# A change to a kernel

A Trainium2 kernel in raw Bass. Each change is traced through the code before it is run; then its result is given, and at the end why.

## The inputs

From the reference program:

~~~python
D_MODEL = 1024
BATCH = 1
SEQ = 512
DEPTH = 2
HEAD_DIM = 64
N_HEADS = D_MODEL // HEAD_DIM
BRANCH_WIDTH = N_HEADS * HEAD_DIM
N_MIXERS = 2
DILATED_PAIRS = ((128, 1), (512, 4), (2048, 16))
N_DIL_GROUPS = len(DILATED_PAIRS)
T5_BUCKETS = 32
T5_MAX_DISTANCE = 1024
GRID_W = 64
NA_ROWS = 8
NA_COLS = 16
NA_COL_BLOCK = 16
NA_SLAB = NA_COL_BLOCK + NA_COLS
RMS_EPS = 1e-6
NEG_INF = -1e30
N_A_LAYERS = (DEPTH + N_MIXERS - 1) // N_MIXERS
N_B_LAYERS = DEPTH // N_MIXERS
A_IN_COLS = N_DIL_GROUPS * 3 * BRANCH_WIDTH + BRANCH_WIDTH
B_IN_COLS = 4 * BRANCH_WIDTH
DEPTH_2 = 1
RWKV_HEADS = 8
RWKV_HEAD_DIM = 64
RWKV_WIDTH = RWKV_HEADS * RWKV_HEAD_DIM
DECAY_LORA = 64
ICLR_LORA = 64
GN_EPS = 64e-5
ATT_HEADS = 8
ATT_HEAD_DIM = 64
ATT_WIDTH = ATT_HEADS * ATT_HEAD_DIM
KV_LATENT = 128
IDX_HEADS = 8
IDX_HEAD_DIM = 64
TOPK_MAX = 256
Q_BLOCK = 128
NUM_BUCKETS = 32
MAX_DISTANCE = 128
NORM_EPS = 1e-6
N_SHIFT = 3 * RWKV_WIDTH + DECAY_LORA + ICLR_LORA
def setup_inputs(seed=0):
    out = dict(first_inputs(seed))
    for name, value in second_inputs(seed + 1).items():
        if name != "x":
            out[name + "_2"] = value
    return out
def setup_inputs(seed=0):
    import zlib
    import numpy as np
    out = dict(_drawn_inputs(seed))
    spreads = {}
    factors = {'norm_gain': 8.0,
     'a_q_gain': 8.0,
     'a_k_gain': 8.0,
     't5_bias': 8.0,
     'b_q_gain': 8.0,
     'b_k_gain': 8.0,
     'b_rpb': 7.016,
     'ada_b_2': 5.012,
     'norm_g_2': 4.584,
     'w2_2': 7.31,
     'a0_2': 2.811,
     'k_k_2': 49.984,
     'k_a_2': 4.95,
     'lnx_g_2': 64.0,
     'lnx_b_2': 200.0,
     'kv_norm_g_2': 24.944,
     'w_uk_2': 3.067,
     'rel_bias_2': 42.914,
     'w0_2': 3.783}
    for name, (base, spread) in spreads.items():
        noise = np.random.default_rng([zlib.crc32(name.encode()), seed]).standard_normal(out[name].shape)
        drawn = base * np.exp(spread * noise) if base else spread * noise
        out[name] = __import__('jax').numpy.asarray(drawn.astype(out[name].dtype))
    for name, factor in factors.items():
        out[name] = (out[name] * factor).astype(out[name].dtype)
    return out
~~~

## The kernel

This version passes the check below. Parts that the changes do not touch are left out, as marked.

~~~python
from contextlib import ExitStack
import numpy as np
import concourse.bass as bass
from concourse import mybir
F32 = mybir.dt.float32
F32R = mybir.dt.float32r
ALU = mybir.AluOpType
ACT = mybir.ActivationFunctionType
P = 128
SEQ = 512
D = 1024
KT = D // P
HEADS = 16
HD = 64
PAIRS = HEADS // 2
EPS = 1e-6
MODS = 3 * KT
ADA_SLOTS = 3
RING = 3
PRE = 2
ZU = 4
# ... lines 22 to 34 left out
CH = 64
LINE = 16
NCH = SEQ // CH
# ... lines 38 to 107 left out
    T.held = []
    nc.all_engine_barrier()
def col(tile, k):
    return tile[:, k:k + 1]
def stage_in(nc, T, I, next_src):
    with ExitStack() as ctx:
        sb = lambda n, s: ctx.enter_context(nc.sbuf_tensor(n, s, F32))
        sem = lambda n: T.sem(n)
        ps_t = ctx.enter_context(nc.psum_tensor("si_turn", [P, 4, 512], F32))
        ps_rows = ctx.enter_context(nc.psum_tensor("si_rows", [P, 2, 512], F32))
        ps_ss = ctx.enter_context(nc.psum_tensor("si_ss", [P, 512], F32))
# ... lines 119 to 129 left out
        s_sq, s_ss, s_ln, s_eps = sem("si_sq"), sem("si_ss"), sem("si_ln"), sem("si_eps")
        sq = sb("si_sq_x", [P, KT, SEQ])
# ... lines 132 to 135 left out
        s_wh, s_wl = [sem(f"si_w_high{j}") for j in range(PRE)], sem("si_w_low")
# ... lines 137 to 256 left out
def idle_products(nc, T, out, count):
    for _ in range(count):
        nc.tensor.matmul(out, T.pair_ones_r, T.pair_ones_r, start=True, stop=True)
# ... lines 260 to 266 left out
def first_two(pe, nc, outs, high, low, T, s_hh, s_low, done):
    matmul = nc.tensor.matmul
    idle_products(nc, T, outs[0][:, 0:P], 10)
    for k in range(KT):
        pe.wait_ge(s_hh, k + 1)
        for out, wh, wl in zip(outs, high, low):
            matmul(out, wl[:, k, :], T.HH[:, k, :], start=(k == 0), stop=False)
            matmul(out, wh[:, k, :], T.HH[:, k, :], start=False, stop=False)
    for k in range(KT):
        pe.wait_ge(s_low, k + 1)
        for out, wh in zip(outs, high):
            mm = matmul(out, wh[:, k, :], T.HL[:, k, :], start=False, stop=(k == KT - 1))
            if k == KT - 1:
                mm.then_inc(done, 1)
RAW_LOW = 2
def attention_layer(nc, T, I, L):
    G = L.groups
    NQK = 2 * G
# ... lines 285 to 290 left out
    EARLY = 2
    ROWS = 4
# ... lines 293 to 297 left out
    X, Y, HH, HL = L.x, L.y, T.HH, T.HL
# ... lines 299 to 314 left out
    place = {b: n for n, b in enumerate(order)}
    slot0 = T.slot0
    T.slot0 = (slot0 + N_RING) % RING
# ... lines 318 to 332 left out
    def slot_of(b):
        if b[0] == "v":
            return RING + b[2]
        return (slot0 + b[1] + (N_RING if b[0] == "next" else 0)) % RING
# ... lines 337 to 351 left out
    with ExitStack() as ctx:
        sb = lambda n, s: ctx.enter_context(nc.sbuf_tensor(f"{name}_{n}", s, F32))
        pb = lambda n, s: ctx.enter_context(nc.psum_tensor(f"{name}_{n}", s, F32))
        rb = lambda n, s: ctx.enter_context(nc.sbuf_tensor(f"{name}_{n}", s, F32R))
        sem = lambda n: T.sem(f"{name}_{n}")
        raw = sb("w_raw", [P, RAW, KT, P])
        wh, wl = T.wh, T.wl
# ... lines 359 to 363 left out
        sq = sb("sq", [P, 2, SEQ])
        sqh, sql = rb("sq_high", [P, SEQ]), rb("sq_low", [P, SEQ])
        gtmp = sq[:, 0, :]
        rn = sb("rn", [P, SEQ])
        bias = sb("bias", [P, L.bias_heads, L.bias_cols])
# ... lines 369 to 378 left out
        if L.masked:
# ... lines 380 to 387 left out
            cvec, cact, adab = sb("cvec", [P, KT]), sb("cact", [P, KT]), sb("adab", [P, MODS])
            ps_mod = pb("mod", [P, 512])
            s_cin, s_ce, s_c, s_mod = sem("c_in"), sem("c_exp"), sem("c_step"), sem("mod")
            s_ada = [sem(f"ada{i}") for i in range(ADA_SLOTS)]
        ps_proj = pb("proj", [P, 2, 512])
        ps_s = pb("scores", [P, L.score_banks, 512])
        ps_pt = pb("turned", [P, 2, 512])
        ps_ss = pb("ss", [P, 512])
# ... lines 396 to 401 left out
        s_wh, s_wl = sem("w_high"), sem("w_low")
        s_hh, s_yh = sem("h_high"), sem("y_high")
        s_yl = sem("y_low")
        s_bias = [sem(f"bias{i}") for i in range(L.bias_heads)]
        s_bm = sem("bias_masked")
        s_nsq, s_nss, s_nln, s_nr, s_ht = sem("nsq"), sem("nss"), sem("nln"), sem("nr"), sem("ht")
        s_low = sem("h_low")
        s_g, s_acc = sem("gains_ready"), sem("squares_added")
        s_proj, s_pf = sem("projected"), sem("proj_free")
        s_sq, s_ss, s_ln, s_r = sem("squared"), sem("sum_sq"), sem("ln"), sem("r")
        s_sqh, s_sql = sem("sq_high"), sem("sq_low")
        s_ge, s_gl, s_gs = sem("gate_exp"), sem("gate_ln"), sem("gate_step")
        s_Sh = sem("shared_bank_half")
        s_S, s_l1, s_l2 = sem("scores_ready"), sem("peak_a"), sem("logits_ready")
        s_exp = sem("probs_ready")
        s_Ta, s_Tb, s_pa, s_pbk = sem("turned_a"), sem("turned_b"), sem("pt_a"), sem("pt_b")
# ... lines 418 to 423 stand in the diff
        in_slot = [[u for u in range(UNITS) if L.at[u] == s] for s in range(SLOTS)]
        block = ctx.enter_context(nc.Block())
        @block.sync
        def _(sp):
# ... lines 428 to 431 left out
            with nc.allow_non_contiguous_dma(reason="per-feature gains, once"):
                for half in range(2):
                    for n, (src, gi) in enumerate(L.gain_src):
                        sp.dma_start(gains[half * HD:(half + 1) * HD, n:n + 1], src(gi)).then_inc(s_small, 16)
            if L.masked:
                sp.dma_start(T.band[:, :], I["k_band"]).then_inc(s_band, 16)
                with nc.allow_non_contiguous_dma(reason="per-feature vectors, once"):
                    for dst, src, k in ((cvec, I["c_2"][0], KT), (adab, I["ada_b_2"][0], MODS)):
                        sp.dma_start(dst[:, :], src.rearrange("(k p) -> p k", p=P)).then_inc(s_cin, 16)
            for n in range(RAW, len(order)):
                sp.wait_ge(s_wl, n - RAW + 1)
                load(n)
        @block.tensor
        def _(pe):
            def sum_squares(p, u):
                n = NQK * p + u
                pe.wait_ge(s_sql, n + 1)
                if n:
                    pe.wait_ge(s_ln, n)
# ... lines 451 to 539 left out
            def out_product(m, k):
                b = ("ring", NR * PAIRS + m)
                i = slot_of(b)
                if k == 0:
                    pe.wait_ge(s_wl, place[b] + 1)
# ... lines 545 to 547 left out
                        pe.wait_ge(s_xn, m - 1)
                if m < EARLY:
                    pe.wait_ge(s_yl, k + 1)
                mm = split_product(nc, ps_proj[:, m % 2, :], wh[:, i, k, :], wl[:, i, k, :], HH[:, k, :], HL[:, k, :],
# ... lines 552 to 557 stand in the diff
            def modulate(n):
                if n == 0:
                    pe.wait_ge(s_as, MODS)
                mm = nc.tensor.matmul(ps_mod[:, n:n + 1], ada_sum[:, n // KT, n % KT * P:(n % KT + 1) * P],
                                      T.ones[:, 0:1], start=True, stop=True)
                if n == MODS - 1:
                    mm.then_inc(s_mod, 1)
            def raw_two():
                outs = [(proj_bank(u), slot_of(("ring", u))) for u in range(2)]
                for k in range(KT):
                    if k == KT - 1:
                        pe.wait_ge(s_last_row, 2)
                    for out, i in outs:
                        nc.tensor.matmul(out, wl[:, i, k, :], HH[:, k, :], start=(k == 0), stop=False)
                        mm = nc.tensor.matmul(out, wh[:, i, k, :], HH[:, k, :], start=False, stop=False)
                    mm.then_inc(s_high_used, 1)
                    if k == 1:
                        pe.wait_ge(s_sum, 1)
                        nc.tensor.matmul(ps_ss[:, :], T.ones, T.rn[:, :], start=True, stop=True).then_inc(s_row_ss, 1)
                for k in range(KT):
                    if k >= RAW_LOW:
                        pe.wait_ge(s_raw_low, k - RAW_LOW + 1)
                    for out, i in outs:
                        mm = nc.tensor.matmul(out, wh[:, i, k, :], HL[:, k, :], start=False, stop=(k == KT - 1))
                        if k == KT - 1:
                            mm.then_inc(s_proj, 1)
                    if k < KT - 1:
                        mm.then_inc(s_low_used, 1)
# ... lines 586 to 588 left out
            def a_steps():
                for t in range(STEPS + 1):
# ... lines 591 to 593 left out
                    for half in range(2):
                        slot = 2 * r + half
# ... lines 596 to 627 left out
                a_steps()
            for k in range(KT - 2, KT):
                early_out(k)
            for m in range(KT):
# ... lines 632 to 643 stand in the diff
                act.dma_start((raw_bias if L.masked else bias)[:, head % L.bias_heads, :], L.bias_ap(head))\
                    .then_inc(s_bias[head % L.bias_heads], 16)
            def split_high(b):
                n = place[b]
                act.wait_ge(s_w[n % RAW], 16 * (n // RAW + 1))
                wait_slot_free(act, b)
                nc.scalar.activation(high(slot_of(b)), raw[:, n % RAW, :, :], ACT.Copy).then_inc(s_wh, 1)
            nc.scalar.activation(sq[:, 0, :], X[:, KT - 1, :], ACT.Square).then_inc(s_last_sq, 1)
            nc.scalar.activation(Y[:, KT - 1, :], X[:, KT - 1, :], ACT.Copy, scale=col(ngain, KT - 1)).then_inc(s_last_row, 1)
            act.wait_ge(s_last_row, 1)
            nc.scalar.activation(HH[:, KT - 1, :], Y[:, KT - 1, :], ACT.Copy).then_inc(s_last_row, 1)
            act.wait_ge(s_row_ss, 1)
            nc.scalar.activation(T.rn[:, :], ps_ss[:, :], ACT.Ln, scale=1.0 / D, bias=T.eps[:, 0:1]).then_inc(s_row_ln, 1)
            act.wait_ge(s_row_ln, 1)
            nc.scalar.activation(T.rn[:, :], T.rn[:, :], ACT.Exp, scale=-0.5).then_inc(s_row_r, 1)
            for b in order[:RING - PRE]:
                split_high(b)
            for k in range(KT):
                act.wait_ge(s_ht, k + 1)
                act.wait_ge(s_high_used, k + 1)
                nc.scalar.activation(HH[:, k, :], Y[:, k, :], ACT.Copy).then_inc(s_hh, 1)
# ... lines 665 to 702 left out
            def exps(t, h):
# ... lines 704 to 711 left out
                nc.scalar.activation(into[:, h, 0:n], logits[:, h, 0:n], ACT.Exp, scale=-1.0,
                                     bias=col(peak, 2 * h + 1), accum_out=col(total, h)).then_inc(s_exp, 1)
# ... lines 714 to 750 left out
            def a_steps():
                for t in range(STEPS + 1):
                    p, r = divmod(t, ROWS)
                    for half in range(2):
                        slot = 2 * r + half
# ... lines 756 to 766 left out
            def b_steps():
                for t in range(STEPS + 1):
# ... lines 769 to 780 left out
                    elif t < STEPS:
                        y_high(2 * r)
                        if r < ROWS - 1:
                            y_high(2 * r + 1)
                    if t and ADA_SLOTS + t - 1 < MODS:
                        act.wait_ge(s_as, t)
                        load_ada(ADA_SLOTS + t - 1)
            if L.masked:
                b_steps()
# ... lines 790 to 796 stand in the diff
                if m == 0:
                    act.wait_ge(s_pf, UNITS * PAIRS)
# ... lines 799 to 808 stand in the diff
                n = place[b]
                pool.wait_ge(s_wh, n + 1)
                nc.gpsimd.tensor_tensor(low(slot_of(b)), raw[:, n % RAW, :, :], high(slot_of(b)),
                                        ALU.subtract).then_inc(s_wl, 1)
            def mask(head):
# ... lines 814 to 817 left out
                for c0, w, r0, m0 in L.mask_plan:
                    nc.gpsimd.tensor_tensor(bias[:, head % L.bias_heads, c0:c0 + w], raw_bias[:, head % L.bias_heads, r0:r0 + w],
                                            T.band[:, m0:m0 + w], ALU.add).then_inc(s_bm, 1)
            for b in order[:RING - PRE]:
                split_low(b)
            def after_unit(p, u):
                if u < NQK:
                    n = NQK * p + u
                    pool.wait_ge(s_sqh, n + 1)
                    nc.gpsimd.tensor_tensor(sql[:, :], sq[:, u % 2, :], sqh[:, :], ALU.subtract).then_inc(s_sql, 1)
# ... lines 828 to 840 left out
                        if head < HEADS:
                            mask(head)
            for k in range(KT):
                pool.wait_ge(s_yh, k + 1)
# ... lines 845 to 850 stand in the diff
                dve.wait_ge(s_proj, u + 1)
                nc.vector.tensor_tensor(proj_bank(u), proj_bank(u), T.rn[:, :], ALU.mult).then_inc(s_scaled, 1)
            dve.wait_ge(s_last_sq, 1)
            nc.vector.tensor_tensor(T.rn[:, :], T.rn[:, :], sq[:, 0, :], ALU.add).then_inc(s_sum, 1)
            for k in range(RAW_LOW, KT):
                if k == KT - 1:
                    dve.wait_ge(s_last_row, 2)
                nc.vector.tensor_tensor(HL[:, k, :], Y[:, k, :], HH[:, k, :], ALU.subtract).then_inc(s_raw_low, 1)
            dve.wait_ge(s_raw_low, KT - RAW_LOW)
            dve.wait_ge(s_row_r, 1)
            for k in range(KT):
                nc.vector.tensor_tensor(Y[:, k, :], Y[:, k, :], T.rn[:, :], ALU.mult).then_inc(s_ht, 1)
            for k in range(KT):
                if k == 2:
                    scale_unit(0)
                dve.wait_ge(s_hh, k + 1)
                if k < KT - 1:
                    dve.wait_ge(s_low_used, k + 1)
                else:
                    dve.wait_ge(s_proj, 2)
                nc.vector.tensor_tensor(HL[:, k, :], Y[:, k, :], HH[:, k, :], ALU.subtract).then_inc(s_low, 1)
            scale_unit(1)
            dve.wait_ge(s_small, 16 * 2 * NQK)
            for n in range(0, NQK, 2):
                nc.vector.tensor_scalar(col(gains, n), col(gains, n), HD ** -0.5, None, ALU.mult).then_inc(s_g, 1)
# ... lines 876 to 985 left out
            def add_ada(n):
# ... lines 987 to 991 left out
                else:
                    dve.wait_ge(s_as, n - 2)
                    nc.vector.scalar_tensor_tensor(out=into, in0=rows, scalar=col(cact, n // 3), in1=into,
                                                   op0=ALU.mult, op1=ALU.add).then_inc(s_as, 1)
            def b_steps():
                for t in range(STEPS + 1):
# ... lines 998 to 1010 left out
                    if t < MODS:
                        add_ada(t)
                    if p < PAIRS - 1 and r == ROWS - 1:
# ... lines 1014 to 1016 left out
            if L.masked:
                b_steps()
            else:
# ... lines 1020 to 1026 stand in the diff
                nc.vector.tensor_tensor(out, i0, i1, ALU.add).then_inc(s_xn, 1)
                if 2 <= m < KT - 1:
                    add_square(nc, dve, T, sq, s_nsq, s_acc, m - 1)
                if m == KT - 2:
                    add_square(nc, dve, T, sq, s_nsq, s_acc, m)
def layer_a_space(T, I):
    L = Space()
    L.w_in, L.x, L.index = "a_w_in", T.X0, 0
    width = HEADS * HD
    L.w_cols = lambda i, p: ((i // 2 * 3 + i % 2) * width if i < 6 else 9 * width if i == 6
                             else ((i - 7) * 3 + 2) * width) + p * P
    return L
def dilated_attention(nc, T, I, L):
    NQK, GATE, V0, VT = 6, 6, 7, 12
    UNITS, NR, VB, RAW = 13, 8, 2, 3
    EARLY, ROWS = 5, 4
    STEPS = PAIRS * ROWS
    VW = 3 * P
    WIN, BIAS = 256, 6 * P
# ... lines 1046 to 1053 left out
    X, Y, HH, HL = T.X0, T.Y, T.HH, T.HL
# ... lines 1055 to 1083 left out
    place = {b: n for n, b in enumerate(order)}
    LATE_BLOCK = {0: ("ring", OUT0 + 5), 1: ("ring", OUT0 + 6), 2: ("ring", OUT0 + 7), 5: ("next", 0), 6: ("next", 1)}
    slot0 = T.slot0
    T.slot0 = (slot0 + ring_no(N_RING)) % RING
# ... lines 1088 to 1093 left out
        elif b[1] in IN_V:
# ... lines 1095 to 1101 left out
    def slot_of(b):
        if b[0] == "v":
            return RING + b[2]
        if b[0] == "ring" and b[1] in IN_V:
            return RING + IN_V.index(b[1])
        return (slot0 + (ring_no(N_RING) + b[1] if b[0] == "next" else ring_no(b[1]))) % RING
# ... lines 1108 to 1130 left out
    with ExitStack() as ctx:
        sb = lambda n, s: ctx.enter_context(nc.sbuf_tensor(f"a_{n}", s, F32))
        pb = lambda n, s: ctx.enter_context(nc.psum_tensor(f"a_{n}", s, F32))
        rb = lambda n, s: ctx.enter_context(nc.sbuf_tensor(f"a_{n}", s, F32R))
        sem = lambda n: T.sem(f"a_{n}")
        raw = sb("w_raw", [P, RAW, KT, P])
        wh, wl = T.wh, T.wl
# ... lines 1138 to 1142 left out
        sq = sb("sq", [P, 2, SEQ])
        sqh, sql = rb("sq_high", [P, SEQ]), rb("sq_low", [P, SEQ])
        gtmp = sq[:, 0, :]
        rn = sb("rn", [P, SEQ])
        bias = sb("bias", [P, 2, BIAS])
# ... lines 1148 to 1155 left out
        ps_proj = pb("proj", [P, 2, 512])
# ... lines 1157 to 1159 left out
        ps_ss = pb("ss", [P, 512])
# ... lines 1161 to 1167 left out
        s_wh, s_wl = sem("w_high"), sem("w_low")
        s_hh, s_yh, s_yl, s_ht, s_low = sem("h_high"), sem("y_high"), sem("y_low"), sem("ht"), sem("h_low")
        s_bias, s_neg = [sem(f"bias{h}") for h in range(2)], sem("bias_edges")
        s_nsq, s_nss, s_nln, s_nr = sem("nsq"), sem("nss"), sem("nln"), sem("nr")
        s_g, s_acc = sem("gains_ready"), sem("squares_added")
        s_proj, s_pf = sem("projected"), sem("proj_free")
        s_sq, s_ss, s_ln, s_r = sem("squared"), sem("sum_sq"), sem("ln"), sem("r")
# ... lines 1175 to 1182 left out
        s_free, s_gained, s_raw_high, s_raw_low = (
            sem(n) for n in ("rows_free", "rows_gained", "raw_rows_high", "raw_rows_low"))
# ... lines 1185 to 1346 left out
            def split_high(b):
                n = place[b]
                act.wait_ge(s_w[n % RAW], 16 * (n // RAW + 1))
                wait_slot_free(act, b)
                nc.scalar.activation(high(slot_of(b)), raw[:, n % RAW, :, :], ACT.Copy).then_inc(s_wh, 1)
# ... lines 1352 to 1622 left out
    L = Space()
    L.name, L.index, L.groups = "b", 1, 1
    L.w_in, L.w_out = "b_w_in", "b_w_out"
    L.x, L.y, L.x_out = T.Y, T.X0, T.X0
    L.raw, L.v_after, L.turn_v = 3, [], True
    L.score_banks, L.bank_per_head = 2, True
    width = HEADS * HD
    L.w_cols = lambda i, p: (0, 1, 3, 2)[i] * width + p * P
    L.gain_src = [(lambda g: I["b_q_gain"][0].rearrange("(d o) -> d o", o=1), 0),
                  (lambda g: I["b_k_gain"][0].rearrange("(d o) -> d o", o=1), 0)]
    L.at = [0, 2, 4, 6, 7]
    L.masked = True
    L.squares_at = [(2, 5), (3, 4)]
    L.head_banks = [0, 1, 2, 3, 0]
    L.bias_cols, L.raw_cols, L.max_cols = B_MASK, 256, 256
    L.bias_heads, L.bias_at = 4, 0
# ... lines 1639 to 1642 left out
    L.score_plan = [[(h, h, c0, 0, k0, w, c0 + w == 256) for k0, c0, w in pieces(r) for h in range(2)] for r in range(4)]
    L.bias_plan = [[((0, 1), (0, 0), 256, 0, s0)] for s0 in seg0]
    L.act_chunks = lambda h, n: 0 if h else n
    L.turn_at = lambda h, c: (h, c * P)
    L.o_at = lambda t: (t % 2, 384)
    L.chunks = [[(r, 0), ((r + 1) % 4, 0)] for r in range(4)]
    L.mask_plan = [(c0, 256, 0, c0) for c0 in (0, 256, 512)]
    L.bias_ap = lambda h: bass.AP(tensor=I["scr_b"].tensor, offset=h * 8 * B_Y * 8 + HD,
                                  ap=[[8, 16], [B_Y * 8, 8], [1, 256]])
# ... lines 1652 to 1655 left out
    L.reorder = reorder
    return L
class Ring:
    def __init__(self, nc, T, name, tile, blocks, first=PRE):
# ... lines 1660 to 1677 left out
C_SHIFTED = 13
TILE0 = dict(pr=0, pk=4, pv=8, wdad=12, q=13, ckv=17, qi=18, ki=22)
C_INDEX = 17
C_TILES = 23
# ... lines 1682 to 1685 left out
S_RAW = 3
# ... lines 1687 to 1689 left out
def modulated_projections(nc, T, I):
    X, HH, HL = T.X0, T.HH, T.HL
    with ExitStack() as ctx:
        sb = lambda n, s: ctx.enter_context(nc.sbuf_tensor(f"m_{n}", s, F32))
        pb = lambda n, s: ctx.enter_context(nc.psum_tensor(f"m_{n}", s, F32))
        sem = lambda n: T.sem(f"m_{n}")
        rb = lambda n, s: ctx.enter_context(nc.sbuf_tensor(f"m_{n}", s, F32R))
        wt = sb("wt", [P, 6, KT, P])
        wh, wl = T.wh, T.wl
# ... lines 1699 to 1707 stand in the diff
        ps_mod, ps_wi = pb("mod", [P, 512]), pb("wi", [P, 512])
        ps = pb("proj", [P, 4, 512])
        ps_ss = pb("ss", [P, 512])
        s_wip, s_wit = sem("wi_product"), sem("wi_kept")
        s_latg, s_wwi = sem("latent_gain"), sem("wwi")
        s_mod, s_modk = sem("mod"), sem("mod_kept")
        s_nln, s_ht = sem("lat_ln"), sem("ht")
        s_low = sem("h_low")
        s_proj, s_take = sem("projected"), sem("taken")
        s_hh, s_wh, s_wl, s_wi = sem("h_high"), sem("w_high"), sem("w_low"), sem("wwi_split")
# ... lines 1718 to 1730 left out
        slot = lambda u: (slot0 + u) % RING
        T.slot0 = (slot0 + NU) % RING
        WI_AT = 3
        block = ctx.enter_context(nc.Block())
        @block.sync
        def _(sp):
            for n in range(PRE, len(blocks)):
                ring.load(sp, n)
# ... lines 1739 to 1744 stand in the diff
                c0 = S_PLAN[u][2]
                sp.dma_start(T.wraw[:, u, :, :], w_in[:, :, c0:c0 + P]).then_inc(T.s_wr[u], 16)
            for h in range(8):
                sp.dma_start(T.table[:, h, :], bass.AP(tensor=I["scr_c"].tensor, offset=h * C_REL,
# ... lines 1749 to 1756 stand in the diff
                    for k in range(KT):
                        mm = split_product(nc, ps_wi[0:8, :], wwh[:, k, :], wwl[:, k, :], HH[:, k, :], HL[:, k, :], k == 0,
                                           k == KT - 1)
                    mm.then_inc(s_wip, 1)
                if u == WI_AT + 1:
                    pe.wait_ge(s_wit, 1)
                    for i in range(4):
                        mm = nc.tensor.transpose(ps_mod[:, 32 + 8 * i:40 + 8 * i], wit[:, i * P:(i + 1) * P],
                                                 T.ident[0:8, 0:8])
                    mm.then_inc(s_mod, 1)
                if u >= PRE:
                    pe.wait_ge(s_wl, u - PRE + 1)
                if u >= 4:
# ... lines 1770 to 1780 stand in the diff
        def _(act):
            def split_high(u):
                ring.wait(act, u)
# ... lines 1784 to 1800 stand in the diff
                    nc.scalar.activation(rn[:, :], ps_ss[:, :], ACT.Ln, scale=1.0 / P, bias=T.eps[:, 0:1]).then_inc(s_nln, 1)
                    act.wait_ge(s_nln, 1)
                    nc.scalar.activation(rn[:, :], rn[:, :], ACT.Exp, scale=-0.5).then_inc(s_lr, 1)
            for j in range(PRE):
                act.wait_ge(T.s_wr[j], 16)
                act.wait_ge(s_proj, NU - RING + j + 1)
                nc.scalar.activation(wh[:, slot(NU + j), :, :], T.wraw[:, j, :, :], ACT.Copy).then_inc(s_wh, 1)
        @block.gpsimd
        def _(pool):
            def split_low(u):
                pool.wait_ge(s_wh, u - PRE + 1)
                nc.gpsimd.tensor_tensor(wl[:, slot(u), :, :], ring.at(u) if u < NU else T.wraw[:, u - NU, :, :],
                                        wh[:, slot(u), :, :], ALU.subtract).then_inc(s_wl, 1)
            for u in range(PRE, RING):
                split_low(u)
            pool.wait_ge(s_wi, 1)
            nc.gpsimd.tensor_tensor(wwl[:, :, :], wwi[:, :, :], wwh[:, :, :], ALU.subtract).then_inc(s_wi, 1)
            for u in range(RING, NU + PRE):
# ... lines 1819 to 1834 stand in the diff
                if u == WI_AT:
                    dve.wait_ge(s_wip, 1)
                    nc.vector.tensor_copy(v(wit[:, :])[:, :, ::-1], v(ps_wi[0:8, :])).then_inc(s_wit, 1)
                if u == WI_AT + 1:
                    dve.wait_ge(s_mod, 1)
                    nc.vector.tensor_copy(T.wi[:, :], ps_mod[:, 32:64])
                src, out = ps[:, u % 4, :], T.tile(tile)
                if kind == "ckv":
                    dve.wait_ge(s_lr, 1)
# ... lines 1844 to 1850 stand in the diff
                    nc.vector.tensor_copy(out, src).then_inc(s_take, 1)
TOPK = 128
REMOVED = -3e38
def sparse_attention(nc, T, I):
    QI, KI, Q, LAT = TILE0["qi"], TILE0["ki"], TILE0["q"], TILE0["ckv"]
    AH, HP = 8, 4
    STEPS = 4 * HP
    index = [(i, j) for i in range(1, 4) for j in range(HP)]
    NI = len(index)
    ROUNDS = TOPK // 8
    with ExitStack() as ctx:
        sb = lambda n, s: ctx.enter_context(nc.sbuf_tensor(f"s_{n}", s, F32))
        pb = lambda n, s: ctx.enter_context(nc.psum_tensor(f"s_{n}", s, F32))
        sem = lambda n: T.sem(f"s_{n}")
        rb = lambda n, s: ctx.enter_context(nc.sbuf_tensor(f"s_{n}", s, F32R))
# ... lines 1866 to 1870 left out
        wh, wl = T.wh, T.wl
        now, before = sb("now", [P, 2, SEQ]), T.Y[:, 2:4, :]
# ... lines 1873 to 1883 left out
        s_ix, s_rl, s_sc = sem("index"), sem("relu"), sem("score")
# ... lines 1885 to 1888 left out
        s_mu, s_onemu, s_wh, s_wl = sem("mu"), sem("one_minus_mu"), sem("w_high"), sem("w_low")
        s_wr = T.s_wr
        s_proj, s_pt_k, s_mix, s_zero = sem("projected"), sem("parts_kept"), sem("mixed"), sem("zero")
# ... lines 1892 to 1895 left out
        slot = lambda u: (slot0 + u) % RING
        T.slot0 = (slot0 + NU) % RING
# ... lines 1898 to 1909 left out
        MADE = ["w", "a", "ss", "bonus"]
        SCAL = ["tanh", "e_w", "ln_w", "sig_w", "e_a", "ln_a", "sig_a", "ln_s", "inv_s", "e_before", "e_neg", "dwc", "e_l", "e_after"]
        POOL = ["omka", "w0", "a0", "sq", "ka", "k", "am", "km", "bhm", "khm", "bonus"]
        VECT = ["kq", "scan", "floor", "l_before", "kk", "b", "l_after", "weighted", "bm", "rt", "bonus"]
        made, scaled, pooled, veced = (lambda n: MADE.index(n) + 1), (lambda n: SCAL.index(n) + 1), \
# ... lines 1915 to 2050 left out
        def _(act):
            def split_high(u):
                act.wait_ge(s_wr[u % RAW], 16 * (u // RAW + 1))
                if u >= RING:
                    act.wait_ge(s_proj, u - RING + 1)
                nc.scalar.activation(wh[:, slot(u), :, :], wraw[:, u % RAW, :, :], ACT.Copy).then_inc(s_wh, 1)
# ... lines 2057 to 2091 left out
            def prepare(*names):
                t = F.t
                for name in names:
                    if name in ("e_w", "e_a"):
# ... lines 2096 to 2098 left out
                        op = nc.scalar.activation(t[0] if name == "e_w" else t[2], extra, ACT.Exp, scale=-1.0,
                                                  bias=T.rvec[:, at, 0:1])
# ... lines 2101 to 2387 left out
def recurrent(nc, T, I, next_src):
# ... lines 2389 to 2401 left out
    BANKS = 4
# ... lines 2403 to 2406 left out
    with ExitStack() as ctx:
        sb = lambda n, s: ctx.enter_context(nc.sbuf_tensor(f"r_{n}", s, F32))
        pb = lambda n, s: ctx.enter_context(nc.psum_tensor(f"r_{n}", s, F32))
        sem = lambda n: T.sem(f"r_{n}")
# ... lines 2411 to 2414 left out
        mt, X, Z = (sb(n, [P, NCH, CH]) for n in ("mt", "x", "z"))
# ... lines 2416 to 2421 left out
        wl, vec = T.rwl, T.rvec
# ... lines 2423 to 2442 left out
        SCAL = ["kq", "e_w", "e_a", "ln_w", "sig_w", "ln_a", "sig_a", "ln_s", "inv_s", "e_before", "e_neg", "dwc", "e_l",
                "e_after", "r_weighted"]
        scaled = lambda p, name: len(SCAL) * (p - 1) + SCAL.index(name) + 1
# ... lines 2446 to 2998 left out
def merge(nc, T, I, out):
    X, HH, HL, Y = T.X0, T.HH, T.HL, T.Y
    BANKS = 6
    SPLIT = ZU + 1
    with ExitStack() as ctx:
        sb = lambda n, s: ctx.enter_context(nc.sbuf_tensor(f"f_{n}", s, F32))
        pb = lambda n, s: ctx.enter_context(nc.psum_tensor(f"f_{n}", s, F32))
        sem = lambda n: T.sem(f"f_{n}")
# ... lines 3007 to 3017 left out
        sq, rn = sb("sq", [P, 2, SEQ]), sb("rn", [P, LINE])
        scaled = sb("scaled", [P, 2, SEQ])
        fg = sb("fg", [P, KT])
        otok = Y[:, :, :].rearrange("p (r h) n -> p r (h n)", r=4)
        ps = T.z_banks + [pb(f"p{n}", [P, 512]) for n in range(BANKS - ZU)]
# ... lines 3023 to 3025 left out
        s_proj, s_exp, s_sig, s_step, s_take = sem("projected"), sem("exp"), sem("sigmoid"), sem("step"), sem("taken")
        s_y, s_m = sem("gated"), sem("merged")
        s_wh, s_wl, s_yh, s_yl, s_mh, s_ml = (
            sem(n) for n in ("w_high", "w_low", "y_high", "y_low", "merged_high", "merged_low"))
        s_acc = sem("squares_added")
        s_norm = [sem("normal_dve"), sem("normal_act")]
        s_sq, s_ss, s_ln, s_r, s_o, s_turn, s_tok = (
            sem(n) for n in ("sq", "ss", "ln", "r", "o", "turned", "token_major"))
# ... lines 3034 to 3131 left out
        def _(act):
            def split_high(b):
                if b == SPLIT:
                    act.wait_ge(T.s_next_raw, 16)
                else:
                    ring.wait(act, b)
                if b >= ZU + RING:
                    product_done(act, last_use[b - RING])
                nc.scalar.activation(high(b)[:, :, :], raw_of(b), ACT.Copy).then_inc(s_wh, 1)
# ... lines 3141 to 3278 left out
def build(nc, I, out):
# ... lines 3280 to 3282 left out
    with ExitStack() as ctx:
        sb = lambda n, s: ctx.enter_context(nc.sbuf_tensor(n, s, F32))
        T = Space()
        T.held = []
        def sem(name):
            T.held.append(nc.alloc_semaphore(name=name))
            return T.held[-1]
        T.sem = sem
        T.stored = nc.alloc_semaphore(name="stored")
        T.s_kvw, T.s_tab = nc.alloc_semaphore(name="kv_weights"), nc.alloc_semaphore(name="rel_table")
        T.s_scr = nc.alloc_semaphore(name="tables_stored")
        T.s_rvec = nc.alloc_semaphore(name="rwkv_vectors")
        T.s_next_raw = nc.alloc_semaphore(name="merge_w_raw")
        T.s_wr = [nc.alloc_semaphore(name=f"sparse_w{i}") for i in range(S_RAW)]
        T.consts = sb("consts", [P, CONST_COLS["all"][1]])
        part = lambda n: T.consts[:, CONST_COLS[n][0]:CONST_COLS[n][0] + CONST_COLS[n][1]]
        T.ident, T.ones, T.pair_ones = part("ident"), part("ones"), part("pair_ones")
        T.X0, T.Y = sb("X0", [P, KT, SEQ]), sb("Y", [P, KT, SEQ])
        T.HH, T.HL = (ctx.enter_context(nc.sbuf_tensor(n, [P, KT, SEQ], F32R)) for n in ("h_high", "h_low"))
        ctx.enter_context(nc.sbuf_tensor("edge", [P, LINE // 2 + 2 * LINE], F32, side="right"))
        rings = ctx.enter_context(ExitStack())
        ring = lambda name, slots: rings.enter_context(nc.sbuf_tensor(name, [P, slots, KT, P], F32R, side="right"))
        T.wh, T.wl = ring("w_high", RING), ring("w_low", RING)
        T.slot0 = 0
        T.pair_ones_r = ctx.enter_context(nc.sbuf_tensor("pair_ones_r", [P, P], F32R))[:, :]
        T.eps = sb("eps", [P, LINE])
        T.norm_gain = sb("norm_gain", [P, 4, KT])
        T.rn = sb("rn", [P, SEQ])
# ... lines 3311 to 3316 stand in the diff
        b.next_src = lambda j: w_in[:, :, M_PLAN[j][2]:M_PLAN[j][2] + P]
        stage_in(nc, T, I, lambda j: first_block(I, a, j))
        retire(nc, T)
        dilated_attention(nc, T, I, a)
# ... lines 3321 to 3323 left out
        with nc.sbuf_tensor("rwkv_in", [P, C_SHIFTED, SEQ], F32) as rw, \
                nc.sbuf_tensor("rwkv_w", [P, 512], F32) as T.rwl, nc.sbuf_tensor("rwkv_vec", [P, 8, 4], F32) as T.rvec, \
                nc.sbuf_tensor("index_in", [P, C_TILES - C_INDEX, SEQ], F32) as index_in, \
                nc.sbuf_tensor("sparse_w_raw", [P, S_RAW, KT, P], F32) as T.wraw, \
                nc.sbuf_tensor("rwkv_masks", [P, SEQ], F32) as rwkv_masks, nc.sbuf_tensor("rwkv_decay", [P, 4, NCH], F32) as rwkv_decay:
# ... lines 3329 to 3337 left out
            with nc.sbuf_tensor("sparse_in", [P, C_INDEX - C_SHIFTED, SEQ], F32) as sp_in, \
                    nc.sbuf_tensor("sparse_table", [P, 8, 512], F32) as T.table:
# ... lines 3340 to 3349 left out
            T.z_banks = [ctx.enter_context(nc.psum_tensor(f"z{n}", [P, 512], F32)) for n in range(ZU)]
# ... lines 3351 to 3368 left out
~~~

## The check

Each version is built for the chip and then run in the instruction-level simulator with its race detector on. The run must end, and the outputs must be finite and agree with the reference within bounds. A version can fail by a data race, a semaphore race, a deadlock, NaN or inf, wrong values, a read of memory that it has not written, or a refusal by the build. The simulator fills memory that was never written with NaN and refuses most reads of bytes that still belong to an earlier tile.

## Change 1, to the kernel above

~~~diff
--- before.py
+++ after.py
@@ -418,6 +418,8 @@
         s_O, s_rc, s_pn = sem("o_ready"), sem("inv_ready"), sem("probs_normal")
         s_y = sem("y_kept")
         s_op, s_xn = sem("out_proj"), sem("x_new")
+        s_free, s_gained, s_raw_high, s_next_low = (sem(n) for n in ("rows_free", "rows_gained", "raw_rows_high", "next_raw_low"))
+        s_mods, s_shift, s_shift_row = sem("mods_ready"), sem("shift_split"), sem("shift_rows")
         s_last_sq, s_last_row, s_sum, s_raw_low = sem("last_square"), sem("last_raw_row"), sem("sum_added"), sem("raw_rows_low")
         s_high_used, s_low_used, s_scaled = sem("raw_high_used"), sem("raw_low_used"), sem("units_scaled")
         s_row_ss, s_row_ln, s_row_r = sem("row_ss"), sem("row_ln"), sem("row_r")
@@ -552,6 +554,8 @@
                                    k == 0, k == KT - 1)
                 if k == KT - 1:
                     mm.then_inc(s_op, 1)
+                elif m == KT - 1:
+                    mm.then_inc(s_free, 1)
             def early_out(k):
                 for m in range(EARLY):
                     out_product(m, k)
@@ -632,12 +636,16 @@
                 if m >= EARLY:
                     for k in range(KT):
                         out_product(m, k)
-            pe.wait_ge(s_ln, NQK * PAIRS)
-            pe.wait_ge(s_acc, KT - 2)
-            nc.tensor.matmul(ps_ss[:, :], T.ones, T.rn[:, :], start=True, stop=False)
-            pe.wait_ge(s_nsq, KT)
-            nc.tensor.matmul(ps_ss[:, :], T.ones, sq[:, (KT - 1) % 2, :], start=False, stop=True).then_inc(s_nss, 1)
-            idle_products(nc, T, ps_proj[:, 0, :][:, 0:P], 20)
+            pe.wait_ge(s_mods, 1)
+            pe.wait_ge(s_shift, 2)
+            for j in range(PRE):
+                pe.wait_ge(s_wl, place["next", j] + 1)
+                i = slot_of(("next", j))
+                for k in range(KT):
+                    nc.tensor.matmul(ps_mod[0:2, j * P:(j + 1) * P], T.shift[:, k, :], wl[:, i, k, :], start=(k == 0), stop=False)
+                    mm = nc.tensor.matmul(ps_mod[0:2, j * P:(j + 1) * P], T.shift[:, k, :], wh[:, i, k, :], start=False,
+                                          stop=(k == KT - 1))
+            mm.then_inc(s_shift_row, 1)
         @block.scalar
         def _(act):
             def load_bias(head):
@@ -790,7 +798,7 @@
             else:
                 a_steps()
             y_high(KT - 1)
-            for m in range(KT):
+            for m in range(KT - 1):
                 if first_free + m < len(order):
                     split_high(order[first_free + m])
                 act.wait_ge(s_xn, m + 1)
@@ -799,10 +807,16 @@
                 if m >= 3:
                     act.wait_ge(s_acc, m - 2)
                 nc.scalar.activation(sq[:, m % 2, :] if m else T.rn[:, :], L.x_out[:, m, :], ACT.Square).then_inc(s_nsq, 1)
-            act.wait_ge(s_nss, 1)
-            nc.scalar.activation(T.rn[:, :], ps_ss[:, :], ACT.Ln, scale=1.0 / D, bias=T.eps[:, 0:1]).then_inc(s_nln, 1)
-            act.wait_ge(s_nln, 1)
-            nc.scalar.activation(T.rn[:, :], T.rn[:, :], ACT.Exp, scale=-0.5).then_inc(s_nr, 1)
+                if m == 2:
+                    act.wait_ge(s_mods, 2)
+                if m >= 2:
+                    nc.scalar.activation(X[:, m, :], L.x_out[:, m, :], ACT.Copy, scale=col(T.scl, m)).then_inc(s_gained, 1)
+            for k in range(2, KT - 1):
+                act.wait_ge(s_gained, k - 1)
+                act.wait_ge(s_free, k + 1)
+                nc.scalar.activation(HH[:, k, :], X[:, k, :], ACT.Copy).then_inc(s_raw_high, 1)
+            act.wait_ge(s_shift_row, 1)
+            nc.scalar.activation(T.shift_rows, ps_mod[0:2, 0:2 * P], ACT.Copy)
         @block.gpsimd
         def _(pool):
             def split_low(b):
@@ -845,6 +859,9 @@
                 nc.gpsimd.tensor_tensor(HL[:, k, :], Y[:, k, :], HH[:, k, :], ALU.subtract).then_inc(s_yl, 1)
             for b in order[first_free:]:
                 split_low(b)
+            for k in range(2, 2 + RAW_LOW):
+                pool.wait_ge(s_raw_high, k - 1)
+                nc.gpsimd.tensor_tensor(HL[:, k, :], X[:, k, :], HH[:, k, :], ALU.subtract).then_inc(s_next_low, 1)
         @block.vector
         def _(dve):
             def scale_unit(u):
@@ -1020,7 +1037,13 @@
                 a_steps()
             if L.masked:
                 dve.wait_ge(s_mod, 1)
-                nc.vector.tensor_tensor(T.mod[:, :], ps_mod[:, 0:MODS], adab[:, :], ALU.add)
+                nc.vector.tensor_tensor(T.mod[:, :], ps_mod[:, 0:MODS], adab[:, :], ALU.add).then_inc(s_mods, 1)
+                dve.wait_ge(s_mods, 1)
+                nc.vector.scalar_tensor_tensor(out=T.scl[:, 0:KT], in0=T.mod[:, KT:2 * KT], scalar=1.0, in1=T.norm_gain[:, 2, :],
+                                               op0=ALU.add, op1=ALU.mult).then_inc(s_mods, 1)
+                nc.vector.tensor_copy(T.shift[:, :, 0], T.mod[:, 0:KT]).then_inc(s_shift, 1)
+                dve.wait_ge(s_shift, 1)
+                nc.vector.tensor_tensor(T.shift[:, :, 1], T.mod[:, 0:KT], T.shift[:, :, 0], ALU.subtract).then_inc(s_shift, 1)
             for m in range(KT):
                 dve.wait_ge(s_op, m + 1)
                 out, i0, i1 = L.reorder(L.x_out[:, m, :], ps_proj[:, m % 2, :], X[:, m, :])
@@ -1699,9 +1722,14 @@
         wwi, wit = sb("wwi", [P, KT, 8]), sb("wit", [8, SEQ])
         wwh, wwl = rb("wwi_high", [P, KT, 8]), rb("wwi_low", [P, KT, 8])
         ht_own = sb("ht", [P, 2, SEQ])
-        ht = lambda k: T.Y[:, 2 + k, :] if k < KT - 2 else ht_own[:, k - KT + 2, :]
-        ng = T.norm_gain[:, 2, :]
-        scl = sb("scl", [P, LINE])
+        ht = lambda k: T.Y[:, k, :] if k >= 2 else ht_own[:, k, :]
+        scl = T.scl
+        ROWS = [2, 3, 4, 5, 6, 0, 1, 7]
+        shift_of = sb("shift_of", [P, LINE])
+        s_last_sq, s_gained, s_raw_high, s_raw_low = sem("last_square"), sem("rows_gained"), sem("raw_rows_high"), sem("raw_rows_low")
+        s_sum, s_row_ss, s_row_ln, s_row_r = sem("sum_added"), sem("row_ss"), sem("row_ln"), sem("row_r")
+        s_high_used, s_low_used, s_scaled, s_fixed = sem("raw_high_used"), sem("raw_low_used"), sem("scaled"), sem("shifted")
+        s_shift, s_shift_of = sem("shift_product"), sem("shift_kept")
         sq = sb("sq", [P, 1, SEQ])
         rn = sb("rn", [P, SEQ])
         latg = sb("latg", [P, 1])
@@ -1739,6 +1767,7 @@
             with nc.allow_non_contiguous_dma(reason="per-feature vectors, once"):
                 sp.dma_start(latg[:, :], I["kv_norm_g_2"][0].rearrange("(d o) -> d o", o=1)).then_inc(s_latg, 16)
                 sp.dma_start(wwi[:, :, :], w_in[:, :, C_COLS["wi"]:C_COLS["wi"] + 8]).then_inc(s_wwi, 16)
+            sp.wait_ge(s_shift, 1)
             sp.dma_start(T.wuk, I["w_uk_2"][0].rearrange("c h d -> c (h d)")).then_inc(T.s_kvw, 16)
             sp.dma_start(T.wuv, I["w_uv_2"][0].rearrange("c h d -> c (h d)")).then_inc(T.s_kvw, 16)
             for u in range(S_RAW):
@@ -1749,8 +1778,32 @@
                                                        ap=[[1, P], [1, 512]])).then_inc(T.s_tab, 16)
         @block.tensor
         def _(pe):
-            first_two(pe, nc, [ps[:, u, :] for u in range(2)], [wh[:, slot(u)] for u in range(2)],
-                      [wl[:, slot(u)] for u in range(2)], T, s_hh, s_low, s_proj)
+            def raw_two():
+                outs = [(ps[:, u, :], slot(u)) for u in range(2)]
+                for n, k in enumerate(ROWS):
+                    if n >= 5:
+                        pe.wait_ge(s_raw_high, n - 4)
+                    for out, i in outs:
+                        nc.tensor.matmul(out, wl[:, i, k, :], HH[:, k, :], start=(n == 0), stop=False)
+                        mm = nc.tensor.matmul(out, wh[:, i, k, :], HH[:, k, :], start=False, stop=False)
+                    mm.then_inc(s_high_used, 1)
+                    if n == 1:
+                        for u in range(2):
+                            mm = nc.tensor.matmul(ps_mod[:, u:u + 1], T.shift_rows[:, u * P:(u + 1) * P], T.ones[0:2, 0:1], start=True,
+                                                  stop=True)
+                        mm.then_inc(s_shift, 1)
+                        pe.wait_ge(s_sum, 1)
+                        nc.tensor.matmul(ps_ss[:, :], T.ones, T.rn[:, :], start=True, stop=True).then_inc(s_row_ss, 1)
+                for n, k in enumerate(ROWS):
+                    if n >= RAW_LOW:
+                        pe.wait_ge(s_raw_low, n - RAW_LOW + 1)
+                    for out, i in outs:
+                        mm = nc.tensor.matmul(out, wh[:, i, k, :], HL[:, k, :], start=False, stop=(n == KT - 1))
+                        if n == KT - 1:
+                            mm.then_inc(s_proj, 1)
+                    if n < KT - 1:
+                        mm.then_inc(s_low_used, 1)
+            raw_two()
             for u in range(NU):
                 if u == WI_AT:
                     pe.wait_ge(s_wi, 2)
@@ -1770,11 +1823,14 @@
                     pe.wait_ge(s_take, u - 3)
                 if u < PRE:
                     continue
-                for k in range(KT):
+                for n, k in enumerate(ROWS):
+                    if u == PRE:
+                        pe.wait_ge(s_low, n + 1)
                     mm = split_product(nc, ps[:, u % 4, :], wh[:, slot(u), k, :], wl[:, slot(u), k, :], HH[:, k, :],
-                                       HL[:, k, :], k == 0, k == KT - 1)
-                    if u == PRE and k == 3:
+                                       HL[:, k, :], n == 0, n == KT - 1)
+                    if u == PRE and n == 5:
                         pe.wait_ge(s_lsq, 1)
+                        pe.wait_ge(s_row_ln, 1)
                         nc.tensor.matmul(ps_ss[:, :], T.ones, sq[:, 0, :], start=True, stop=True).then_inc(s_lss, 1)
                 mm.then_inc(s_proj, 1)
         @block.scalar
@@ -1784,17 +1840,36 @@
                 if u >= RING:
                     act.wait_ge(s_proj, u - RING + 1)
                 nc.scalar.activation(wh[:, slot(u), :, :], ring.at(u), ACT.Copy).then_inc(s_wh, 1)
-            for k in range(KT):
-                act.wait_ge(s_ht, k + 1)
+            def raw_row(k):
+                nc.scalar.activation(ht(k), X[:, k, :], ACT.Copy, scale=col(scl, k)).then_inc(s_gained, 1)
+                act.wait_ge(s_gained, ROWS.index(k) - 4)
+                nc.scalar.activation(HH[:, k, :], ht(k), ACT.Copy).then_inc(s_raw_high, 1)
+            nc.scalar.activation(sq[:, 0, :], X[:, KT - 1, :], ACT.Square).then_inc(s_last_sq, 1)
+            raw_row(0)
+            raw_row(1)
+            act.wait_ge(s_shift, 1)
+            nc.scalar.activation(shift_of[:, 0:2], ps_mod[:, 0:2], ACT.Copy).then_inc(s_shift_of, 1)
+            act.wait_ge(s_row_ss, 1)
+            nc.scalar.activation(T.rn[:, :], ps_ss[:, :], ACT.Ln, scale=1.0 / D, bias=T.eps[:, 0:1]).then_inc(s_row_ln, 1)
+            act.wait_ge(s_row_ln, 1)
+            nc.scalar.activation(T.rn[:, :], T.rn[:, :], ACT.Exp, scale=-0.5).then_inc(s_row_r, 1)
+            raw_row(KT - 1)
+            split_high(2)
+            for n, k in enumerate(ROWS):
+                act.wait_ge(s_ht, n + 1)
+                act.wait_ge(s_high_used, n + 1)
                 nc.scalar.activation(HH[:, k, :], ht(k), ACT.Identity, bias=T.mod[:, k:k + 1]).then_inc(s_hh, 1)
-            split_high(2)
+            act.wait_ge(s_shift_of, 1)
+            for u in range(2):
+                act.wait_ge(s_scaled, u + 1)
+                nc.scalar.activation(ps[:, u, :], ps[:, u, :], ACT.Identity, bias=col(shift_of, u)).then_inc(s_fixed, 1)
             act.wait_ge(s_wwi, 16)
             nc.scalar.activation(wwh[:, :, :], wwi[:, :, :], ACT.Copy).then_inc(s_wi, 1)
             for u, (kind, tile) in enumerate(plan):
                 if u >= 1 and u - 1 + RING < NU:
                     split_high(u - 1 + RING)
                 if kind == "ckv":
-                    act.wait_ge(s_proj, u + 1)
+                    act.wait_ge(s_fixed, u + 1)
                     nc.scalar.activation(sq[:, 0, :], ps[:, u % 4, :], ACT.Square).then_inc(s_lsq, 1)
                     act.wait_ge(s_lss, 1)
                     act.wait_ge(s_ht, KT)
@@ -1819,16 +1894,31 @@
                 split_low(u)
         @block.vector
         def _(dve):
-            nc.vector.scalar_tensor_tensor(out=scl[:, 0:KT], in0=T.mod[:, KT:2 * KT], scalar=1.0, in1=ng,
-                                           op0=ALU.add, op1=ALU.mult).then_inc(s_modk, 1)
-            dve.wait_ge(s_modk, 1)
-            for k in range(KT):
-                nc.vector.scalar_tensor_tensor(out=ht(k), in0=X[:, k, :], scalar=col(scl, k), in1=T.rn[:, :],
-                                               op0=ALU.mult, op1=ALU.mult).then_inc(s_ht, 1)
-            for k in range(KT):
-                dve.wait_ge(s_hh, k + 1)
+            dve.wait_ge(s_last_sq, 1)
+            nc.vector.tensor_tensor(T.rn[:, :], T.rn[:, :], sq[:, 0, :], ALU.add).then_inc(s_sum, 1)
+            for n, k in enumerate(ROWS):
+                if n >= RAW_LOW:
+                    if n >= 5:
+                        dve.wait_ge(s_raw_high, n - 4)
+                    nc.vector.tensor_tensor(HL[:, k, :], ht(k), HH[:, k, :], ALU.subtract).then_inc(s_raw_low, 1)
+            dve.wait_ge(s_raw_low, KT - RAW_LOW)
+            dve.wait_ge(s_row_r, 1)
+            for k in ROWS:
+                nc.vector.tensor_tensor(ht(k), ht(k), T.rn[:, :], ALU.mult).then_inc(s_ht, 1)
+            def scale_unit(u):
+                dve.wait_ge(s_proj, u + 1)
+                nc.vector.tensor_tensor(ps[:, u, :], ps[:, u, :], T.rn[:, :], ALU.mult).then_inc(s_scaled, 1)
+            for n, k in enumerate(ROWS):
+                if n == 2:
+                    scale_unit(0)
+                dve.wait_ge(s_hh, n + 1)
+                if n < KT - 1:
+                    dve.wait_ge(s_low_used, n + 1)
+                else:
+                    dve.wait_ge(s_proj, 2)
                 nc.vector.scalar_tensor_tensor(out=HL[:, k, :], in0=ht(k), scalar=T.mod[:, k:k + 1], in1=HH[:, k, :],
                                                op0=ALU.add, op1=ALU.subtract).then_inc(s_low, 1)
+            scale_unit(1)
             dve.wait_ge(s_latg, 16)
             v = lambda a: a.rearrange("p (r j) -> p r j", j=P)
             for u, (kind, tile) in enumerate(plan):
@@ -1844,7 +1934,10 @@
                     nc.vector.scalar_tensor_tensor(out=out, in0=src, scalar=latg[:, 0:1], in1=rn[:, :], op0=ALU.mult,
                                                    op1=ALU.mult).then_inc(s_take, 1)
                 elif kind == "qi":
-                    dve.wait_ge(s_proj, u + 1)
+                    if u < 2:
+                        dve.wait_ge(s_fixed, u + 1)
+                    else:
+                        dve.wait_ge(s_proj, u + 1)
                     nc.vector.tensor_copy(v(out)[:, :, ::-1], v(src)).then_inc(s_take, 1)
                 else:
                     dve.wait_ge(s_proj, u + 1)
@@ -3311,6 +3404,8 @@
         T.mod_lines = sb("mod", [P, 2 * LINE])
         T.mod, T.wi = T.mod_lines[:, 0:MODS], sb("wi", [P, 2 * LINE])
         T.causal = part("causal")
+        T.scl, T.shift_rows = sb("scl", [P, LINE]), T.Y[0:2, 0, 0:2 * P]
+        T.shift = ctx.enter_context(nc.sbuf_tensor("shift", [P, KT, 2], F32R))
         a, b = layer_a_space(T, I), layer_b(T, I)
         w_in = I["w_in_2"][0].rearrange("(k p) n -> p k n", p=P)
         a.next_src = lambda j: first_block(I, b, j)
~~~

### Trace

1. Hunks in order.
 - `attention_layer` gains semaphores.
 - `out_product` adds `s_free` for m=7.
 - PE drops the `ps_ss` norm products and idle products, and adds shift products into `ps_mod[0:2, 0:256]`.
 - ACT's output loop shrinks to 7 trips, writes `X` rows 2..6 scaled by `T.scl`, then `HH` rows 2..6, then `T.shift_rows`.
 - Pool writes `HL` rows 2 and 3.
 - DVE makes `T.scl` and `T.shift`.
 - `modulated_projections` gets a new `ht` map, `ROWS`, `raw_two`, a held-back `wuk`/`wuv` DMA, raw rows, a late 1/rms scale, and a shift bias on `ps` banks 0 and 1.
 - `build` allocates `T.scl` (64 B) and `T.shift` (64 B) and places `T.shift_rows` on Y row 0.

2. ACT's loop is now `range(KT - 1)`. Does it still split every block? The tail is 8 output blocks plus 2 next blocks. RING=3 lets out0..out2 be split ahead, leaving out3..out7, next0 and next1: 7 blocks, m=0..6. The definition of `first_free` is left out. With this ring depth, next1 waits for out6, which PE finishes before ACT's trip m=6 must end. The count fits.

3. Square sum. ACT squares m=0 into `T.rn` and m=1..6 into `sq`. DVE adds m-1 for m=2..6, and m=6 on trip 6, so `T.rn` holds rows 0..6. ACT at m=6 waits `s_xn` 7, given before DVE's last `add_square`, and `s_acc` 4. Neither blocks the other. Row 7 is added in the next stage.

4. `X` is `T.Y` and `x_out` is `T.X0`. ACT overwrites X row m after `wait_ge(s_xn, m + 1)`, hence after DVE read that residual row. `T.scl` is covered by `s_mods` 2. `s_gained` reaches 5 (m=2..6), and the loop waits `k - 1` = 1..5.

5. Can HH rows 2..6 be overwritten while PE reads them? `s_free` rises on k=0..6 of m=7, on the last product of each k. ACT waits k+1 = 3..7, total 7. The TensorE page of the Trainium skill says matmuls complete in program order, so earlier m are covered too. Pool writes HL rows 2 and 3 after `s_raw_high` 1 and 2, which follow `s_free`; HL reads of the same k belong to the same split product.

6. DVE's chain: `T.mod` raises `s_mods` to 1, a wait, `T.scl`, then `shift[..,0]`, `wait_ge(s_shift, 1)`, `shift[..,1]`. Every same-engine read-after-write has a wait. `s_shift` ends at 2, as PE requires.

7. PE writes `ps_mod` after `s_mods` 1, so after DVE's read of columns 0..23. j=0 finishes before j=1 starts. The second start clears written-bits in the bank but not data, and j=0 accumulates no more. Operands are [P,2] and [P,128], both F32R, giving [2,128]. `s_wl` for `("next", j)` covers both halves of the weights. ACT's copy waits `s_shift_row`. It lands on Y row 0, whose residual was read before `s_xn` 7.

8. Next stage, ordering between blocks. PE reads HH rows 2..6 and HL rows 2,3 with no wait. They were written in the previous stage; the barrier line is printed in the retire helper, while the call after layer b is in left-out lines. The old code read `T.rn` and the weight ring across the same boundary.

9. `raw_two` counts. ROWS positions 5,6,7 are rows 0,1,7. `raw_row` waits `s_gained` 1,2,3 and yields `s_raw_high` 1,2,3; PE and DVE wait n-4 = 1,2,3. `s_raw_low` comes from n=2..7, total 6; PE waits 1..6. DVE's rows 4,5,6 read Y rows 4..6, which are ht(4..6) under the new map.

10. Cycle through the sum? ACT squares row 7, DVE adds, and PE after n=1 does the shift products and waits `s_sum`, then `s_row_ss`. ACT meanwhile does rows 0 and 1, waits `s_shift` and `s_row_ss`, takes Ln and Exp, then does row 7. PE's n=5,6 need rows 0,1 (done earlier) and n=7 needs row 7, after `s_row_ss`. There is no cycle.

11. Second pass. DVE scales ht in place only after `s_raw_low` 6, which follows all three ACT raw rows. ACT rewrites HH after `s_ht` (DVE finished reading raw HH) and `s_high_used` n+1. DVE rewrites HL after `s_low_used` n+1, or `s_proj` 2 for row 7. At n=2 `scale_unit(0)` waits `s_proj` 1; PE needs only the completed raw lows to get there. PE's u=2 waits `s_low` n+1, so HH and HL are both new by then.

12. Banks 0 and 1. DVE multiplies in PSUM (`s_scaled`), ACT adds the bias (`s_fixed`), and consumers wait `s_fixed`. Does the unchanged `else` branch read unfixed data? PE asks for `s_lsq` inside u=2, so ckv must sit at u=0 or 1, where `s_fixed` reaches 2. The plan itself is not printed; the `qi` branch guards u<2, fitting ckv and qi as the first two. A different kind there would be wrong, but no line shows one.

13. PE at u=2, n=5 waits `s_lsq`: ACT needs `s_fixed`, then `s_scaled` 2, then DVE's HL loop, which needs only `raw_two`. No cycle. `ps_ss` reuse waits `s_row_ln`. `sq` reuse by ACT follows `s_row_ss`, after DVE's add.

14. `ps_mod` columns 0:2 are copied after `s_shift`. Transposes to columns 32..63 come at u=4, after `s_lsq`, which ACT issues after the biases that waited on `s_shift_of`. Bank accesses are ordered. Both operands of the K=2 fp32 product start at partition 0, and the sum of high and low rows is right.

15. Y row 0 lifetime. `T.wuk` and `T.wuv` are defined out of sight. `sp.wait_ge(s_shift, 1)` precedes their DMAs, so `T.shift_rows` has been read. ht no longer uses Y rows 0 and 1.

16. Algebra: `(W·(x·scl))·rn + W·shift` equals the old `W·(x·scl·rn + shift)`. Shift is carried as high plus low and the weights as both halves, so precision holds. Space grows by 128 B for the whole kernel; the total cannot be formed. Semaphore growth is 7 and 15, with retirement between stages.

17. No fault follows from the printed lines. The riskiest access is the early HH overwrite in the output loop, closed by `act.wait_ge(s_free, k + 1)`; next comes the in-PSUM scale and bias, closed by `s_scaled` and `s_fixed`. What remains open is `first_free`, the plan's first two kinds and the space total. The forecast is a pass.

Verdict before the run: it passes the check (chance of passing: 80 in 100).

### Result

The version passed the check. It also gave the right result on a Trainium2 chip.

## Why change 1 passed

A near version deadlocked:

~~~text
DeadlockException: Deadlock detected!
simulate(): machine quiescent with 30 timeline(s) still parked — deadlock:
  core 0 I-11605: parked on SemWait { wait: SyncWait { sync_type: semaphore, id: 136, ant_name: Some("m_w_low"), wait_mode: sem_ge_imm, wait_value: Some(2), wait_reg: None }, receive_overhead_ns: 29 }
  core 0 I-11743: parked on SemWait { wait: SyncWait { sync_type: semaphore, id: 139, ant_name: Some("m_lat_ss"), wait_mode: sem_ge_imm, wait_value: Some(1), wait_reg: None }, receive_overhead_ns: 4 }
[cut]
~~~

From that version to this one:

~~~diff
--- before.py
+++ after.py
@@ -1829,5 +1829,5 @@
                     mm = split_product(nc, ps[:, u % 4, :], wh[:, slot(u), k, :], wl[:, slot(u), k, :], HH[:, k, :],
                                        HL[:, k, :], n == 0, n == KT - 1)
-                    if u == PRE + 1 and n == 1:
+                    if u == PRE and n == 5:
                         pe.wait_ge(s_lsq, 1)
                         pe.wait_ge(s_row_ln, 1)
@@ -1910,4 +1910,6 @@
                 nc.vector.tensor_tensor(ps[:, u, :], ps[:, u, :], T.rn[:, :], ALU.mult).then_inc(s_scaled, 1)
             for n, k in enumerate(ROWS):
+                if n == 2:
+                    scale_unit(0)
                 dve.wait_ge(s_hh, n + 1)
                 if n < KT - 1:
@@ -1917,6 +1919,5 @@
                 nc.vector.scalar_tensor_tensor(out=HL[:, k, :], in0=ht(k), scalar=T.mod[:, k:k + 1], in1=HH[:, k, :],
                                                op0=ALU.add, op1=ALU.subtract).then_inc(s_low, 1)
-            for u in range(2):
-                scale_unit(u)
+            scale_unit(1)
             dve.wait_ge(s_latg, 16)
             v = lambda a: a.rearrange("p (r j) -> p r j", j=P)
~~~

The easiest place to break is the latent's sum of squares inside PE's projection loop. ACT, at `kind == "ckv"`, increments `s_lsq` and then stops at `act.wait_ge(s_lss, 1)`. Only PE's `ps_ss` product gives that increment.

In the near version PE issued it at `u == PRE + 1 and n == 1`, that is u = 3. To reach u = 3, PE must pass `pe.wait_ge(s_wl, u - PRE + 1)`, value 2. The second `s_wl` increment comes from Pool's `split_low(3)`, which needs `s_wh` 2 from ACT's `split_high(3)`. With RING = 3, ACT issues that through `split_high(u - 1 + RING)` on loop trip 1. If ckv is trip 0, ACT never gets there. The message prints both ends: `m_w_low` parked on 2 and `m_lat_ss` parked on 1. The plan is unprinted; these two parks imply that ckv is first.

This version uses `u == PRE and n == 5`, that is u = 2, which needs only `s_wl` 1. `split_high(2)` stands before ACT's loop. PE then waits for `s_lsq`, whose chain through `s_fixed` and `s_scaled` 2 needs no product of u = 2. The rule is the code's: the product that ends the wait must precede any dependence on work queued behind the waiter. The chip result was right as well.

The trace in hindsight. The forecast was right. Step 13 came nearest: it followed `s_lsq` back and found no cycle. It did not follow ACT's next wait, `s_lss`, to `split_high(3)`, where the near version closed its loop.

Step 13, "which needs only `raw_two`", is false: DVE's loop also has `dve.wait_ge(s_hh, n + 1)`, fed by ACT's second pass.
Step 15, "`ht` no longer uses Y rows 0 and 1", is false in its "no longer": the old map `T.Y[:, 2 + k, :]` for k < 6 used rows 2 to 7 and never those two.
Step 16, "7 and 15", is false: the second stage adds 14 semaphores.

Steps 2, 8, 12, 15 and 16 leaned on left-out lines: `first_free`, the retire call, the plan, the places of `T.wuk` and `T.wuv`, and the space total. The pass leaves no fault there on the simulated run, and the build settles the space.

To carry over. When a product that another engine awaits is moved inside a loop with a weight ring, list the ring waits passed before it and check that none needs a split which the waiting engine issues only after that product's semaphore.
